# A change to a kernel

A Trainium2 kernel in raw Bass. Each change is traced through the code before it is run; then its result is given, and at the end why.

## The inputs

From the reference program:

~~~python
D_MODEL = 1024
BATCH = 1
SEQ = 1024
DEPTH = 1
MEM_LEN = 256
RMS_EPS = 1e-5
SSM_HEADS = 8
SSM_HEAD_DIM = 64
SSM_WIDTH = SSM_HEADS * SSM_HEAD_DIM
SSM_STATE = 128
SSM_GROUPS = 2
CONV_WIDTH = 4
CHUNK = 128
CONV_CH = SSM_WIDTH + 2 * SSM_GROUPS * SSM_STATE
ATTN_HEADS = 8
KV_HEADS = 2
Q_PER_KV = ATTN_HEADS // KV_HEADS
HEAD_DIM = 64
ATTN_WIDTH = ATTN_HEADS * HEAD_DIM
KV_WIDTH = KV_HEADS * HEAD_DIM
WINDOW = 128
BLOCK = WINDOW
QKV_COLS = ATTN_WIDTH + 2 * KV_WIDTH
MIX_WIDTH = SSM_WIDTH + ATTN_WIDTH
IN_COLS = SSM_WIDTH + CONV_CH + SSM_HEADS + QKV_COLS
REL_BUCKETS = 32
REL_MAX_DIST = 128
CROSS_HEADS = 4
CROSS_HEAD_DIM = 128
CROSS_WIDTH = CROSS_HEADS * CROSS_HEAD_DIM
N_EXPERTS = 32
TOP_K = 4
D_FF = D_MODEL
SWIGLU_ALPHA = 1.702
SWIGLU_LIMIT = 7.0
MOE_BLOCK = 128
kernel_name = "hybrid_ssd_swa_sink_t5_memxattn_moe"
_drawn_inputs = setup_inputs
def setup_inputs(seed: int = 0) -> dict:
    key = jax.random.key(seed)
    ks = iter(jax.random.split(key, 40))
    L = DEPTH
    f32 = jnp.float32
    def nrm(shape, scale):
        return jax.random.normal(next(ks), shape, f32) * scale
    def gain(shape):
        return 1.0 + nrm(shape, 0.05)
    dt0 = jnp.exp(jax.random.uniform(next(ks), (L, SSM_HEADS), f32)
                  * (math.log(0.1) - math.log(0.001)) + math.log(0.001))
    dt_bias = dt0 + jnp.log(-jnp.expm1(-dt0))
    a_log = jnp.log(jax.random.uniform(next(ks), (L, SSM_HEADS), f32, minval=1.0, maxval=16.0))
    return {
        "x": nrm((BATCH, SEQ, D_MODEL), 1.0),
        "mem": nrm((BATCH, MEM_LEN, D_MODEL), 1.0),
        "g_mix": gain((L, D_MODEL)),
        "w_in": nrm((L, D_MODEL, IN_COLS), D_MODEL ** -0.5),
        "b_qkv": nrm((L, QKV_COLS), 0.02),
        "conv_w": nrm((L, CONV_WIDTH, CONV_CH), CONV_WIDTH ** -0.5),
        "conv_b": nrm((L, CONV_CH), 0.02),
        "dt_bias": dt_bias,
        "a_log": a_log,
        "d_skip": gain((L, SSM_HEADS)),
        "g_ssm_out": gain((L, SSM_WIDTH)),
        "attn_sinks": nrm((L, ATTN_HEADS), 0.5),
        "rel_bias": nrm((REL_BUCKETS, ATTN_HEADS), 0.5),
        "w_out": nrm((L, MIX_WIDTH, D_MODEL), MIX_WIDTH ** -0.5),
        "b_out": nrm((L, D_MODEL), 0.02),
        "g_cross": gain((L, D_MODEL)),
        "g_mem": gain((L, D_MODEL)),
        "w_q_cross": nrm((L, D_MODEL, CROSS_WIDTH), D_MODEL ** -0.5),
        "w_kv_cross": nrm((L, D_MODEL, 2 * CROSS_WIDTH), D_MODEL ** -0.5),
        "w_o_cross": nrm((L, CROSS_WIDTH, D_MODEL), CROSS_WIDTH ** -0.5),
        "g_ffn": gain((L, D_MODEL)),
        "w_router": nrm((L, D_MODEL, N_EXPERTS), D_MODEL ** -0.5),
        "b_router": nrm((L, N_EXPERTS), 0.01),
        "w1": nrm((L, N_EXPERTS, D_MODEL, 2 * D_FF), D_MODEL ** -0.5),
        "b1": nrm((L, N_EXPERTS, 2 * D_FF), 0.01),
        "w2": nrm((L, N_EXPERTS, D_FF, D_MODEL), D_FF ** -0.5),
        "b2": nrm((L, N_EXPERTS, D_MODEL), 0.01),
        "g_final": gain((D_MODEL,)),
    }
def setup_inputs(seed=0):
    import zlib
    import numpy as np
    out = dict(_drawn_inputs(seed))
    spreads = {}
    factors = {'attn_sinks': 7.283, 'g_cross': 3.336, 'b1': 8.0, 'b2': 8.0}
    for name, (base, spread) in spreads.items():
        noise = np.random.default_rng([zlib.crc32(name.encode()), seed]).standard_normal(out[name].shape)
        drawn = base * np.exp(spread * noise) if base else spread * noise
        out[name] = jnp.asarray(drawn.astype(out[name].dtype))
    for name, factor in factors.items():
        out[name] = (out[name] * factor).astype(out[name].dtype)
    return out
~~~

## The kernel

This version passes the check below. Parts that the changes do not touch are left out, as marked.

~~~python
from contextlib import ExitStack
import math
import numpy as np
# ... lines 4 to 9 stand in the diff
ALU = mybir.AluOpType
ACT = mybir.ActivationFunctionType
AX_X = mybir.AxisListType.X
P = 128
D = 1024
SEQ = 1024
NT = SEQ // P
KD = D // P
# ... lines 18 to 20 left out
SH, SP_, SW = 8, 64, 512
# ... lines 22 to 29 left out
NE, TOPK = 32, 4
FF2 = 2048
ALPHA, LIMIT = 1.702, 7.0
PASS = 256
REGION = 1024
MAX_PASSES = NE + SEQ * TOPK // PASS
# ... lines 36 to 41 stand in the diff
        ctx.callback(self.give_back)
    def give_back(self):
        self.nc.clear_and_free_semaphores(list(self.made.values()))
        self.nc.all_engine_barrier()
    def __getitem__(self, name):
# ... lines 47 to 52 stand in the diff
    return ap.unsqueeze(1).to_broadcast([P, n, width])
def row_bcast(ap, n):
    return ap.partition_broadcast(P)
def rstd_of(pool, consts, out, mean_square, n, step, done, at):
    pool.tensor_tensor(out, mean_square, consts[:, 0, 0:n], ALU.add).then_inc(step, 1)
    pool.wait_ge(step, at)
    pool.tensor_tensor(out, out, consts[:, 1, 0:n], ALU.pow).then_inc(done, 1)
def mixer_stage(nc, a, h, scratch):
    with ExitStack() as ctx:
        sb = lambda n, s, d=F32: ctx.enter_context(nc.sbuf_tensor(n, s, d))
        s = Signals(nc, ctx, "mx")
        w_in = sb("w_in_sb", [P, KD, IN_COLS])
        w_out = sb("w_out_sb", [P, KD, D])
# ... lines 66 to 83 left out
        uT = sb("uT", [P, KD, P])
# ... lines 85 to 96 left out
        (draw, nabs, ex, w1p, rest, rw, lnw, dt, av, acs, nacs, ea, te, cd) = (d8[:, i, :] for i in range(14))
        stat = sb("stat", [P, 8])
        norm_c = sb("norm_c", [P, 2, 2])
        spare = sb("spare", [P, 2])
# ... lines 101 to 110 left out
        ps = [ctx.enter_context(nc.psum_tensor(f"mx_b{i}", [P, 512], F32)) for i in range(8)]
# ... lines 112 to 115 left out
        def _(sp):
# ... lines 117 to 125 left out
            for g in range(2):
                rows = w_out_d[SW + 256 * g:SW + 256 * (g + 1), :]
# ... lines 128 to 130 left out
        def _(pool):
# ... lines 132 to 141 left out
            def met():
                pool.tensor_tensor(spare[:, 1:2], norm_c[:, 0, 0:1], norm_c[:, 0, 0:1], ALU.add)
# ... lines 144 to 167 left out
        def _(act):
# ... lines 169 to 183 left out
            src = scratch["bias_rows"]
# ... lines 185 to 191 left out
            def met():
                act.activation(spare[:, 0:1], ident[:, 0:1], ACT.Copy)
# ... lines 194 to 359 left out
        def _(dve):
# ... lines 361 to 369 left out
            with dve.Fori(0, NT) as t:
# ... lines 371 to 390 left out
                dve.scalar_tensor_tensor(rest, w1p, -1.0, ex, ALU.add, ALU.subtract).then_inc(s["rest"], 1)
# ... lines 392 to 429 left out
                        dve.tensor_copy(cd[:, 0:4], ps[2][:, P - 1::P]).then_inc(s["last"], 1)
                        dve.tensor_copy(cd[:, 4:8], ps[3][:, P - 1::P]).then_inc(s["last"], 1)
# ... lines 432 to 463 left out
                dve.tensor_tensor(hd(xs[:, :]), hd(xs[:, :]), over_heads(d_skip, 8, SP_), ALU.mult).then_inc(s["skip"], 1)
                dve.wait_ge(s["yoff"], t + 1)
                dve.wait_ge(s["ea"], t + 1)
                dve.tensor_tensor(hd(y[:, :]), hd(ps[3][:, :]), over_heads(ea, 8, SP_), ALU.mult).then_inc(s["y0"], 1)
                dve.wait_ge(s["y0"], t + 1)
                dve.wait_ge(s["skip"], t + 1)
                dve.tensor_tensor(y[:, :], y[:, :], xs[:, :], ALU.add).then_inc(s["y1"], 1)
                dve.wait_ge(s["y1"], t + 1)
                dve.wait_ge(s["ydiag"], t + 1)
                dve.tensor_tensor(y[:, :], y[:, :], ps[2][:, :], ALU.add).then_inc(s["y2"], 1)
# ... lines 474 to 476 left out
                dve.tensor_tensor(hd(state[:, :]), hd(state[:, :]), over_heads(cd, 8, SP_), ALU.mult).then_inc(s["st_dec"], 1)
                dve.wait_ge(s["st_dec"], t + 1)
                dve.wait_ge(s["st_ps"], t + 1)
                dve.tensor_tensor(state[:, :], state[:, :], ps[0][:, :], ALU.add).then_inc(s["state"], 1)
                dve.wait_ge(s["rstd_g"], t + 1)
                dve.tensor_tensor(y2[:, :].rearrange("p (g n) -> p g n", g=2), y[:, :].rearrange("p (g n) -> p g n", g=2),
                                  over_heads(stat[:, 4:6], 2, 256), ALU.mult).then_inc(s["yn"], 1)
                dve.wait_ge(s["yT_ps"], t + 1)
                dve.tensor_tensor(catT[:, 0:4, :], ps[1][:, :].rearrange("p (c n) -> p c n", c=4),
                                  over_heads(g_ssm[:, :], 4, P), ALU.mult).then_inc(s["cat0"], 1)
                dve.wait_ge(s["mixed"], t + 1)
                dve.wait_ge(s["resid"], t + 1)
                for n in range(2):
                    hn = h[:, bass.ds(t, 1), 512 * n:512 * n + 512].rearrange("p a d -> p (a d)")
                    dve.tensor_tensor(hn, ps[6 + n][:, :], hn, ALU.add).then_inc(s["h1"], 1)
def cross_stage(nc, a, h, gates, plan_row, scratch):
    with ExitStack() as ctx:
        sb = lambda n, s, d=F32: ctx.enter_context(nc.sbuf_tensor(n, s, d))
        s = Signals(nc, ctx, "cx")
        w_kv = sb("w_kv_sb", [P, KD, 2 * XH * XD])
        w_q = sb("w_q_sb", [P, KD, XH * XD])
        w_o = sb("w_o_sb", [P, XH, D])
        w_r = sb("w_router_sb", [P, KD, NE])
        ident = sb("ident2", [P, P])
# ... lines 501 to 507 stand in the diff
        slots = sb("slots", [P, NT, TOPK], I32)
        zero_slots = sb("zero_slots", [P, NE * REGION // P, 2], I32)
        mem = sb("mem_rows", [P, 2, D])
        memT = sb("memT", [P, KD, MEM])
        kxT = sb("kxT", [P, XH, MEM])
        vx = sb("vx", [P, 2, XH * XD])
        stat = sb("stat2", [P, 12])
        norm_c = sb("norm_c2", [P, 2, 2])
        spare = sb("spare2", [P, 2])
        xn = sb("xn", [P, D])
        uT = sb("uT2", [P, KD, P])
# ... lines 519 to 524 left out
        rows = sb("moe_rows", [P, D])
# ... lines 526 to 539 left out
        (c_up, n_pass, n_cum, before, tmp, e_hot) = (pl[:, i, :] for i in range(6))
# ... lines 541 to 545 left out
        bias_all = sb("bias_all", [NE, FF2 + D])
        bias_parts = sb("bias_parts", [NE, 3, FF2 + D], BF16)
        ps = [ctx.enter_context(nc.psum_tensor(f"cx_b{i}", [P, 512], F32)) for i in range(8)]
        block = ctx.enter_context(nc.Block())
        c4 = lambda ap: ap.rearrange("p (c n) -> p c n", c=4)
        tile_of = lambda t: h[:, bass.ds(t, 1), :].rearrange("p a d -> p (a d)")
        @block.sync
        def _(sp):
            sp.dma_start(ident[:, :], a["c_ident"]).then_inc(s["consts"], 16)
            sp.dma_start(upper[:, :], a["c_upper"]).then_inc(s["consts"], 16)
            sp.dma_start(mem[:, :, :], a["mem"][0].rearrange("(m p) d -> p m d", p=P)).then_inc(s["mem"], 16)
            sp.dma_start(w_kv[:, :, :], a["w_kv_cross"][0].rearrange("(k p) n -> p k n", p=P)).then_inc(s["w_kv"], 16)
# ... lines 558 to 566 stand in the diff
            sp.wait_ge(s["bias_parts"], 5)
            sp.dma_start(scratch["bias_parts"].rearrange("e j n -> e (j n)"), bias_parts[:, :, :].rearrange("e j n -> e (j n)")).then_inc(s["parts_out"], 16)
            with sp.Fori(0, NT) as t:
                sp.wait_ge(s["rows"], t + 1)
                sp.dma_start(scratch["rows"][bass.ds(t * P, P), :], rows[:, :]).then_inc(s["rows_out"], 16)
            sp.wait_ge(s["rows_out"], 16 * NT)
            sp.wait_ge(s["parts_out"], 16)
            sp.wait_ge(s["plan"], 4)
            sp.dma_start(scratch["plan"], plan[0:MAX_PASSES + 1, :]).then_inc(s["plan_out"], 16)
            sp.wait_ge(s["plan_out"], 16)
            sp.dma_start(plan_row[0:1, :], scratch["plan"].rearrange("(a p) c -> a (p c)", a=1)).then_inc(s["plan_in"], 16)
            sp.wait_ge(s["plan_in"], 16)
        @block.gpsimd
        def _(pool):
# ... lines 581 to 585 left out
            pool.iota(iota_e[:, :], [[1, NE]], base=0, channel_multiplier=0, allow_small_or_imprecise_dtypes=True).then_inc(s["setup"], 1)
# ... lines 587 to 592 left out
            pool.dma_start(scratch["slot_table"].rearrange("(p f) a -> p (f a)", p=P), zero_slots[:, :, :].rearrange("p f a -> p (f a)")).then_inc(s["table_clear"], 16)
# ... lines 594 to 607 left out
        def _(act):
            act.wait_ge(s["mem"], 16)
            for m in range(2):
                act.activation((xn, rows)[m][:, :], mem[:, m, :], ACT.Square, scale=1 / 32, accum_out=stat[:, m:m + 1]).then_inc(s["mem_ss"], 1)
            act.wait_ge(s["mem_rstd"], 1)
            for m in range(2):
                act.activation(mem[:, m, :], mem[:, m, :], ACT.Copy, scale=stat[:, 2 + m:3 + m]).then_inc(s["mem_n"], 1)
            act.wait_ge(s["kx_ps"], 1)
            for n in range(2):
                act.activation(kxT[:, 2 * n:2 * n + 2, :], ps[2 + n][:, :].rearrange("p (c n) -> p c n", c=2), ACT.Copy).then_inc(s["kxT"], 1)
            def met():
                act.activation(spare[:, 0:1], ident[:, 0:1], ACT.Copy)
            with act.Fori(0, NT) as t:
                act.wait_ge(s["uTr"], 2 * t)
                met()
                act.activation(xn[:, :], tile_of(t), ACT.Square, scale=1 / 32, accum_out=stat[:, 4:5]).then_inc(s["ss"], 1)
                act.wait_ge(s["rstd"], t + 1)
                met()
                act.activation(xn[:, :], tile_of(t), ACT.Copy, scale=stat[:, 5:6]).then_inc(s["xn"], 1)
                act.wait_ge(s["q_ps"], t + 1)
                act.activation(q_tok[:, :], ps[2][:, :], ACT.Copy).then_inc(s["q_tok"], 1)
                act.wait_ge(s["qT_ps"], t + 1)
                act.activation(qT[:, :, :], c4(ps[3][:, :]), ACT.Copy).then_inc(s["qT"], 1)
                act.wait_ge(s["negm"], t + 1)
                for j in range(XH):
                    act.activation(pr[:, j, :], ps[4 + j // 2][:, MEM * (j % 2):MEM * (j % 2) + MEM], ACT.Exp, scale=XD ** -0.5,
                                   bias=sm[:, 1, j:j + 1], accum_out=sm[:, 2, j:j + 1]).then_inc(s["pexp"], 1)
                act.wait_ge(s["pT_ps"], t + 1)
                act.activation(pT[:, 0, :, :], c4(ps[6][:, :]), ACT.Copy).then_inc(s["pT0"], 1)
                act.wait_ge(s["oT_ps"], t + 1)
                act.activation(oT[:, :, :], c4(ps[2][:, :]), ACT.Copy).then_inc(s["oT"], 1)
                act.wait_ge(s["h2"], 2 * t + 2)
# ... lines 640 to 648 stand in the diff
        def _(pe):
            pe.wait_ge(s["consts"], 32)
            pe.wait_ge(s["mem_n"], 2)
# ... lines 652 to 659 left out
            for j in range(XH):
                for k in range(KD):
                    m = pe.matmul(ps[2 + j // 2][:, MEM * (j % 2):MEM * (j % 2) + MEM], w_kv[:, k, XD * j:XD * j + XD], memT[:, k, :],
                                  start=k == 0, stop=k == KD - 1)
# ... lines 664 to 673 left out
            with pe.Fori(0, NT) as t:
                pe.wait_ge(s["xn"], t + 1)
                pe.wait_ge(s["uTr"], 2 * t)
# ... lines 677 to 679 left out
                pe.wait_ge(s["uT"], 2 * t + 2)
# ... lines 681 to 702 left out
                for j in range(XH):
                    for half in range(2):
                        m = pe.matmul(ps[2][:, P * j:P * j + P], vx[:, half, XD * j:XD * j + XD], pT[:, half, j, :],
                                      start=half == 0, stop=half == 1)
# ... lines 707 to 712 left out
                m.then_inc(s["o_ps"], 1)
                pe.wait_ge(s["rows"], t + 1)
                for k in range(KD):
# ... lines 716 to 722 stand in the diff
                pe.wait_ge(s["mask_b"], t + 1)
                pe.matmul(ps[6][:, 0:NE], before_b[:, :], mask_b[:, :], start=True, stop=True).then_inc(s["rank_ps"], 1)
                pe.matmul(ps[7][:, 0:NE], ones_b[:, :], mask_b[:, :], start=True, stop=True).then_inc(s["count_ps"], 1)
        @block.vector
        def _(dve):
# ... lines 728 to 734 stand in the diff
                                      over_heads(gains[:, 0, 4 * n:4 * n + 4], 4, P), ALU.mult).then_inc(s["memT"], 1)
            dve.wait_ge(s["vx_ps"], 1)
            for half in range(2):
                dve.tensor_copy(vx[:, half, :], ps[4 + half][:, :]).then_inc(s["vx"], 1)
            dve.wait_ge(s["bias_all"], 32)
            dve.tensor_copy(bias_parts[:, 0, :], bias_all[:, :]).then_inc(s["bias_parts"], 1)
            for j in range(1, 3):
                dve.wait_ge(s["bias_parts"], 2 * j - 1)
                dve.tensor_tensor(bias_all[:, :], bias_all[:, :], bias_parts[:, j - 1, :],
                                  ALU.subtract).then_inc(s["bias_parts"], 1)
# ... lines 745 to 751 stand in the diff
                dve.wait_ge(s["xnT"], t + 1)
                for n in range(2):
                    dve.tensor_tensor(uT[:, 4 * n:4 * n + 4, :], c4(ps[n][:, :]), over_heads(gains[:, 1, 4 * n:4 * n + 4], 4, P),
                                      ALU.mult).then_inc(s["uT"], 1)
# ... lines 756 to 764 left out
                dve.tensor_tensor(pr[:, :, :], pr[:, :, :], over_heads(sm[:, 3, :], 4, MEM), ALU.mult).then_inc(s["probs"], 1)
                dve.wait_ge(s["pT_ps"], t + 1)
                dve.tensor_copy(pT[:, 1, :, :], c4(ps[7][:, :])).then_inc(s["pT1"], 1)
                dve.wait_ge(s["o_ps"], t + 1)
# ... lines 769 to 778 stand in the diff
                met()
                dve.max(mx[:, :], lg[:, :]).then_inc(s["mx"], 1)
                dve.wait_ge(s["mx"], t + 1)
                dve.tensor_scalar(stat[:, 8:9], mx[:, 0:1], -1.0, None, ALU.mult).then_inc(s["neg1"], 1)
# ... lines 783 to 786 left out
                dve.tensor_tensor(hot[:, :, :], repeated(iota_e[:, :], TOPK, NE), over_heads(ixf[:, :], TOPK, NE),
                                  ALU.is_equal).then_inc(s["hot"], 1)
                dve.wait_ge(s["hot"], t + 1)
                dve.tensor_reduce(mask[:, :], hot[:, :, :].rearrange("p j e -> p e j"), AX_X, ALU.add).then_inc(s["mask"], 1)
# ... lines 791 to 793 left out
                dve.reciprocal(stat[:, 10:11], stat[:, 9:10]).then_inc(s["rge"], 1)
# ... lines 795 to 798 left out
                dve.tensor_tensor(rank[:, :], ps[6][:, 0:NE], carry[:, :], ALU.add).then_inc(s["rank"], 1)
                dve.wait_ge(s["rank"], t + 1)
                dve.wait_ge(s["count_ps"], t + 1)
                dve.tensor_tensor(carry[:, :], ps[7][:, 0:NE], carry[:, :], ALU.add).then_inc(s["carry"], 1)
                dve.tensor_tensor(picked[:, :, :], hot[:, :, :], repeated(rank[:, :], TOPK, NE), ALU.mult).then_inc(s["picked"], 1)
                dve.wait_ge(s["picked"], t + 1)
                dve.tensor_reduce(rank4[:, :], picked[:, :, :], AX_X, ALU.add).then_inc(s["rank4"], 1)
                dve.wait_ge(s["rank4"], t + 1)
                dve.scalar_tensor_tensor(slot_f[:, :], ixf[:, :], float(REGION), rank4[:, :], ALU.mult, ALU.add).then_inc(s["slot_f"], 1)
                dve.wait_ge(s["slot_f"], t + 1)
                dve.tensor_copy(slots[:, bass.ds(t, 1), :].rearrange("p a j -> p (a j)"), slot_f[:, :]).then_inc(s["slots"], 1)
# ... lines 810 to 826 left out
            then(dve.tensor_scalar(expert, expert, float(NE - 1), None, ALU.min))
            then(dve.tensor_scalar(e_hot, iota_e[:, :], expert, None, ALU.is_equal))
            then(dve.tensor_tensor(tmp, e_hot, carry[:, :], ALU.mult))
            then(dve.tensor_reduce(count, tmp, AX_X, ALU.add))
            then(dve.tensor_tensor(nth, iota_i[:, :], first, ALU.subtract))
            then(dve.tensor_scalar(nth, nth, float(REGION // PASS - 1), 0.0, ALU.min, ALU.max))
            then(dve.scalar_tensor_tensor(rem, nth, -float(PASS), count, ALU.mult, ALU.add))
            then(dve.tensor_scalar(base, expert, float(REGION), None, ALU.mult))
            then(dve.scalar_tensor_tensor(base, nth, float(PASS), base, ALU.mult, ALU.add))
# ... lines 836 to 838 left out
            dve.tensor_copy(plan[:, 3:4], n_cum[:, NE - 1:NE]).then_inc(s["plan"], 1)
def expert_stage(nc, a, plan_row, scratch):
# ... lines 841 to 861 stand in the diff
        ps_u = ctx.enter_context(nc.psum_tensor("ex_u", [P, 4, P], F32))
        ps_y = [[ctx.enter_context(nc.psum_tensor(f"ex_y{b}{n}", [P, 512], F32)) for n in range(2)] for b in range(2)]
# ... lines 864 to 916 stand in the diff
                pool.wait_ge(s["out_idx"], 16 * i + 16)
                pool.wait_ge(s["y_left"], 2 * i + 2)
                met()
# ... lines 920 to 963 stand in the diff
                for c in range(FCH):
                    hidden(i, c, nb)
# ... lines 966 to 1053 stand in the diff
        s = Signals(nc, ctx, "cb")
        got = [sb(f"expert_rows{i}", [P, TOPK, D]) for i in range(3)]
        junk = sb("junk", [P, D])
        res = [sb(f"result{i}", [P, D]) for i in range(2)]
        g_fin = sb("g_final_sb", [P, D])
        stat = sb("stat4", [P, 2 * NT])
# ... lines 1060 to 1070 left out
        def _(dve):
            for t in range(NT):
                dve.wait_ge(s[f"got{t % 3}"], 16 * (t // 3 + 1))
                for j in range(TOPK):
                    if j:
                        dve.wait_ge(s["summed"], TOPK * t + j)
                    dve.scalar_tensor_tensor(h[:, t, :], got[t % 3][:, j, :], gates[:, t, j:j + 1], h[:, t, :],
                                             ALU.mult, ALU.add).then_inc(s["summed"], 1)
                dve.wait_ge(s["rstd"], t + 1)
                dve.wait_ge(s["g_fin"], 16)
                if t >= 2:
                    dve.wait_ge(s[f"stored{t % 2}"], 16 * (t // 2))
# ... lines 1083 to 1085 left out
        def _(act):
            for t in range(NT):
                act.wait_ge(s["summed"], TOPK * t + TOPK)
                act.activation(junk[:, :], h[:, t, :], ACT.Square, scale=1 / 32, accum_out=stat[:, 2 * t:2 * t + 1]).then_inc(s["ss"], 1)
        @block.sync
        def _(sp):
            sp.dma_start(g_fin[:, :], a["g_final"].partition_broadcast(P)).then_inc(s["g_fin"], 16)
            def load(t):
                sp.dma_start(got[t % 3][:, :, :], scratch["y"][TOPK * P * t:TOPK * P * (t + 1), :].rearrange(
                    "(p j) d -> p j d", j=TOPK)).then_inc(s[f"got{t % 3}"], 16)
# ... lines 1096 to 1105 left out
def build_program(nc, a, out):
    with ExitStack() as ctx:
        sb = lambda n, s, d=F32: ctx.enter_context(nc.sbuf_tensor(n, s, d))
# ... lines 1109 to 1112 left out
        scratch = {
# ... lines 1114 to 1151 left out
~~~

## The check

Each version is built for the chip and then run in the instruction-level simulator with its race detector on. The run must end, and the outputs must be finite and agree with the reference within bounds. A version can fail by a data race, a semaphore race, a deadlock, NaN or inf, wrong values, a read of memory that it has not written, or a refusal by the build. The simulator fills memory that was never written with NaN and refuses most reads of bytes that still belong to an earlier tile.

## Change 1, to the kernel above

~~~diff
--- before.py
+++ after.py
@@ -4,6 +4,7 @@
 import concourse.bass as bass
 from concourse import mybir
 F32 = mybir.dt.float32
+F32R = mybir.dt.float32r
 BF16 = mybir.dt.bfloat16
 I32 = mybir.dt.int32
 U32 = mybir.dt.uint32
@@ -36,6 +37,7 @@
 FCH = 4
 FW = FF2 // FCH
 GK = FW // 2 // P
+RING = 3
 class Signals:
     def __init__(self, nc, ctx, stage):
         self.nc, self.stage, self.made = nc, stage, {}
@@ -47,6 +49,8 @@
         if name not in self.made:
             self.made[name] = self.nc.alloc_semaphore(f"{self.stage}_{name}")
         return self.made[name]
+def is_first(i):
+    return isinstance(i, int) and i == 0
 def over_heads(ap, n, width):
     return ap.unsqueeze(2).to_broadcast([P, n, width])
 def repeated(ap, n, width):
@@ -501,7 +505,8 @@
         upper = sb("upper2", [P, P])
         before_b = sb("before_b", [P, P], BF16)
         ones_b = sb("ones_b", [P, P], BF16)
-        gains = sb("gains", [P, 3, KD])
+        gains = sb("gains", [P, 2, KD])
+        g_ffn = sb("g_ffn_sb", [P, D])
         b_r = sb("b_router_sb", [P, NE])
         iota_e = sb("iota_e", [P, NE])
         entry = sb("slot_entries", [P, NT, TOPK, 2], I32)
@@ -558,9 +563,10 @@
             sp.dma_start(w_q[:, :, :], a["w_q_cross"][0].rearrange("(k p) n -> p k n", p=P)).then_inc(s["w_q"], 16)
             sp.dma_start(w_o[:, :, :], a["w_o_cross"][0].rearrange("(k p) n -> p k n", p=P)).then_inc(s["w_o"], 16)
             with nc.allow_non_contiguous_dma("gains on partitions"):
-                for i, n in enumerate(["g_mem", "g_cross", "g_ffn"]):
+                for i, n in enumerate(["g_mem", "g_cross"]):
                     sp.dma_start(gains[:, i, :], a[n].rearrange("a (k p) -> p (a k)", p=P)).then_inc(s["gains"], 16)
                 sp.dma_start(w_r[:, :, :], a["w_router"][0].rearrange("(k p) n -> p k n", p=P)).then_inc(s["w_r"], 16)
+            sp.dma_start(g_ffn[:, :], a["g_ffn"][0, :].partition_broadcast(P)).then_inc(s["w_r"], 16)
             sp.dma_start(b_r[:, :], a["b_router"][0, :].partition_broadcast(P)).then_inc(s["w_r"], 16)
             sp.dma_start(bias_all[:, 0:FF2], a["b1"][0]).then_inc(s["bias_all"], 16)
             sp.dma_start(bias_all[:, FF2:], a["b2"][0]).then_inc(s["bias_all"], 16)
@@ -640,9 +646,6 @@
                 act.wait_ge(s["rows_out"], 16 * t)
                 met()
                 act.activation(rows[:, :], tile_of(t), ACT.Square, scale=1 / 32, accum_out=stat[:, 6:7]).then_inc(s["ss2"], 1)
-                act.wait_ge(s["rstd2"], t + 1)
-                met()
-                act.activation(rows[:, :], tile_of(t), ACT.Copy, scale=stat[:, 7:8]).then_inc(s["rows"], 1)
                 act.wait_ge(s["neg1"], t + 1)
                 act.activation(ge[:, :], mx[:, 0:TOPK], ACT.Exp, bias=stat[:, 8:9], accum_out=stat[:, 9:10]).then_inc(s["ge"], 1)
         @block.tensor
@@ -716,7 +719,7 @@
                     m = pe.transpose(ps[k // 4][:, P * (k % 4):P * (k % 4) + P], rows[:, P * k:P * k + P], ident[:, :])
                 m.then_inc(s["rowsT"], 1)
                 pe.wait_ge(s["uTr"], 2 * t + 2)
-                pe.wait_ge(s["w_r"], 32)
+                pe.wait_ge(s["w_r"], 48)
                 for k in range(KD):
                     m = pe.matmul(ps[3][:, 0:NE], uT[:, k, :], w_r[:, k, :], start=k == 0, stop=k == KD - 1)
                 m.then_inc(s["lg_ps"], 1)
@@ -728,7 +731,7 @@
             dve.wait_ge(s["consts"], 32)
             dve.tensor_tensor(before_b[:, :], upper[:, :], ident[:, :], ALU.subtract).then_inc(s["before"], 1)
             dve.wait_ge(s["memT_ps"], 1)
-            dve.wait_ge(s["gains"], 48)
+            dve.wait_ge(s["gains"], 32)
             for m in range(2):
                 for n in range(2):
                     dve.tensor_tensor(memT[:, 4 * n:4 * n + 4, P * m:P * m + P], c4(ps[2 * m + n][:, :]),
@@ -745,7 +748,7 @@
                 dve.wait_ge(s["bias_parts"], 2 * j)
                 dve.tensor_copy(bias_parts[:, j, :], bias_all[:, :]).then_inc(s["bias_parts"], 1)
             dve.wait_ge(s["setup"], 11)
-            dve.wait_ge(s["w_r"], 32)
+            dve.wait_ge(s["w_r"], 48)
             def met():
                 dve.memset(spare[:, 1:2], 0.0)
             with dve.Fori(0, NT) as t:
@@ -769,10 +772,11 @@
                 for n in range(2):
                     hn = h[:, bass.ds(t, 1), 512 * n:512 * n + 512].rearrange("p a d -> p (a d)")
                     dve.tensor_tensor(hn, ps[4 + n][:, :], hn, ALU.add).then_inc(s["h2"], 1)
+                dve.wait_ge(s["rstd2"], t + 1)
+                dve.scalar_tensor_tensor(rows[:, :], tile_of(t), stat[:, 7:8], g_ffn[:, :], ALU.mult, ALU.mult).then_inc(s["rows"], 1)
                 dve.wait_ge(s["rowsT"], t + 1)
                 for n in range(2):
-                    dve.tensor_tensor(uT[:, 4 * n:4 * n + 4, :], c4(ps[n][:, :]), over_heads(gains[:, 2, 4 * n:4 * n + 4], 4, P),
-                                      ALU.mult).then_inc(s["uTr"], 1)
+                    dve.tensor_copy(uT[:, 4 * n:4 * n + 4, :], c4(ps[n][:, :])).then_inc(s["uTr"], 1)
                 dve.wait_ge(s["lg_ps"], t + 1)
                 dve.tensor_tensor(lg[:, :], ps[3][:, 0:NE], b_r[:, :], ALU.add).then_inc(s["lg"], 1)
                 dve.wait_ge(s["lg"], t + 1)
@@ -841,21 +845,21 @@
     with ExitStack() as ctx:
         sb = lambda n, s, d=F32: ctx.enter_context(nc.sbuf_tensor(n, s, d))
         s = Signals(nc, ctx, "ex")
-        w1 = sb("w1_sb", [P, FCH, KD, FW])
-        w2 = sb("w2_sb", [P, FCH, GK, D])
+        raw = sb("raw_pieces", [P, RING, KD // 2 * FW])
+        w1 = sb("w1_parts", [P, 2, 2, KD, FW], F32R)
+        w2 = sb("w2_parts", [P, 2, 2, GK, D], F32R)
         ident = sb("ident3", [P, P])
-        g_ffn = sb("g_ffn_sb", [P, KD])
         bias3 = sb("bias3", [3, FF2 + D], BF16)
         ones3 = sb("ones3", [3, P], BF16)
         idx = sb("row_index", [P, 2, 2], I32)
         out_idx = sb("out_index", [P, 2, 2], I32)
         spare = sb("spare3", [P, 2])
         got = sb("gathered", [P, 2, D])
-        uT = sb("uT3", [P, 2, KD, P])
+        uT = sb("uT3", [P, 2, 2, KD, P], F32R)
         glu = sb("glu", [P, 2, FW // 2])
         sig = sb("sig", [P, 2, FW // 2])
         lin = sb("lin", [P, 2, FW // 2])
-        actT = sb("actT", [P, 2, GK, P])
+        actT = sb("actT", [P, 2, 2, GK, P], F32R)
         y = sb("y_rows", [P, 2, D])
         ps_h = [ctx.enter_context(nc.psum_tensor(f"ex_h{b}", [P, FW], F32)) for b in range(2)]
         ps_g = ctx.enter_context(nc.psum_tensor("ex_g", [P, 2, GK, P], F32))
@@ -864,53 +868,80 @@
         block = ctx.enter_context(nc.Block())
         w1_v = a["w1"][0].rearrange("e (k p) f -> e p k f", p=P)
         w2_v = a["w2"][0].rearrange("e (c k p) d -> e p c k d", k=GK, p=P)
+        pieces = [("w1", 0, 0), ("w1", 0, 1)]
+        for c in range(1, FCH):
+            pieces += [("w1", c, 0), ("w1", c, 1), ("w2", c - 1, 0)]
+        pieces += [("w2", FCH - 1, 0)]
+        NQ = len(pieces)
+        place = {piece: q for q, piece in enumerate(pieces)}
+        def split_count(i, *piece):
+            return i * NQ + (place[piece] + 1)
+        def slots_at(first_slot):
+            return scratch["slot_table"][bass.ds(first_slot, PASS), :].rearrange("(b p) a -> p b a", p=P)
         def passes(eng):
             return eng.value_load(plan_row[0:1, 3:4], min_val=1, max_val=MAX_PASSES)
-        def slots_at(first_slot):
-            return scratch["slot_table"][bass.ds(first_slot, PASS), :].rearrange("(b p) a -> p b a", p=P)
         def plan_of(eng, i, what, most):
             return eng.value_load(plan_row[0:1, bass.ds(i * 4 + what, 1)], min_val=0, max_val=most)
+        def each_pass(eng, n, body):
+            body(0)
+            with eng.Fori(1, n) as i:
+                body(i)
+        def by_blocks(eng, body):
+            def choose(i):
+                two = plan_of(eng, i, 2, 1)
+                with eng.If(two > 0):
+                    body(i, 2)
+                with eng.Else():
+                    body(i, 1)
+            return choose
         @block.sync
         def _(sp):
+            def load(e, q):
+                kind, c, half = pieces[q]
+                if kind == "w1":
+                    src = w1_v[bass.ds(e, 1), :, 4 * half:4 * half + 4, FW * c:FW * c + FW].rearrange("a p k f -> (a p) k f")
+                else:
+                    src = w2_v[bass.ds(e, 1), :, c, :, :].rearrange("a p k d -> (a p) k d")
+                sp.dma_start(raw[:, q % RING, :].rearrange("p (k f) -> p k f", f=src.shape[-1]), src).then_inc(s[f"raw_{q % RING}"], 16)
+            def body(i):
+                e = plan_of(sp, i, 0, NE - 1)
+                for q in range(NQ):
+                    if q >= RING or not is_first(i):
+                        sp.wait_ge(s["split"], i * NQ + (q - RING + 1))
+                    load(e, q)
             sp.dma_start(ident[:, :], a["c_ident"]).then_inc(s["consts"], 16)
-            with nc.allow_non_contiguous_dma("gains on partitions"):
-                sp.dma_start(g_ffn[:, :], a["g_ffn"].rearrange("a (k p) -> p (a k)", p=P)).then_inc(s["consts"], 16)
             n = passes(sp)
-            with sp.Fori(0, n) as i:
-                e = plan_of(sp, i, 0, NE - 1)
-                for c in range(FCH):
-                    if c == FCH - 1:
-                        sp.wait_ge(s["bias_used"], i)
-                        sp.dma_start(bias3[:, :], scratch["bias_parts"][bass.ds(e, 1), :, :].rearrange("a j n -> (a j) n")).then_inc(s["bias3"], 16)
-                    sp.wait_ge(s[f"done_{c}"] if c < FCH - 1 else s["bias_used"], i)
-                    sp.dma_start(w1[:, c, :, :], w1_v[bass.ds(e, 1), :, :, FW * c:FW * c + FW].rearrange("a p k f -> (a p) k f")).then_inc(s[f"w1_{c}"], 16)
-                    sp.dma_start(w2[:, c, :, :], w2_v[bass.ds(e, 1), :, c, :, :].rearrange("a p k d -> (a p) k d")).then_inc(s[f"w2_{c}"], 16)
+            each_pass(sp, n, body)
+            e = plan_of(sp, n, 0, NE - 1)
+            sp.wait_ge(s["split"], n * NQ)
+            for q in range(2):
+                load(e, q)
         @block.gpsimd
         def _(pool):
-            pool.memset(ones3[:, :], 1.0).then_inc(s["ones3"], 1)
+            pool.memset(ones3[:, :], 1.0).then_inc(s["cleared"], 1)
+            pool.memset(spare[:, :], 0.0).then_inc(s["cleared"], 1)
+            pool.memset(y[:, :, :], 0.0).then_inc(s["cleared"], 1)
+            pool.wait_ge(s["cleared"], 3)
             def met():
                 pool.tensor_tensor(spare[:, 0:1], spare[:, 1:2], spare[:, 1:2], ALU.add).then_inc(s["met"], 1)
-            pool.memset(spare[:, :], 0.0).then_inc(s["ones3"], 1)
-            pool.wait_ge(s["ones3"], 2)
-            n = passes(pool)
             def gather(i, mets):
                 first_slot = plan_of(pool, i, 1, NE * REGION - PASS)
-                pool.wait_ge(s["uT_ps"], 4 * i)
+                if not is_first(i):
+                    pool.wait_ge(s["uT_ps"], 4 * i)
                 with nc.allow_non_contiguous_dma("256 row numbers"):
                     pool.dma_start(idx[:, :, :], slots_at(first_slot)).then_inc(s["idx"], 16)
-                if mets is not None:
+                if not is_first(i):
                     pool.wait_ge(s["met"], mets)
                 pool.wait_ge(s["idx"], 16 * i + 16)
                 met()
                 for b in range(2):
                     pool.indirect_dma_start(got[:, b, :], None, scratch["rows"],
                                             bass.IndirectOffsetOnAxis(ap=idx[:, b, 0:1], axis=0)).then_inc(s["got"], 16)
-            pool.memset(y[:, :, :], 0.0).then_inc(s["ones3"], 1)
-            gather(0, None)
-            with pool.Fori(0, n) as i:
+            def body(i):
                 gather(i + 1, 2 * i + 1)
                 first_slot = plan_of(pool, i, 1, NE * REGION - PASS)
-                pool.wait_ge(s["stored"], 32 * i)
+                if not is_first(i):
+                    pool.wait_ge(s["stored"], 32 * i)
                 with nc.allow_non_contiguous_dma("256 row numbers"):
                     pool.dma_start(out_idx[:, :, :], slots_at(first_slot)).then_inc(s["out_idx"], 16)
                 pool.wait_ge(s["met"], 2 * i + 2)
@@ -920,44 +951,51 @@
                 for b in range(2):
                     pool.indirect_dma_start(scratch["y"], bass.IndirectOffsetOnAxis(ap=out_idx[:, b, 1:2], axis=0), y[:, b, :], None,
                                             bounds_check=SEQ * TOPK - 1, oob_is_err=False).then_inc(s["stored"], 16)
+            gather(0, None)
+            n = passes(pool)
+            each_pass(pool, n, body)
             pool.wait_ge(s["stored"], 32 * n)
         @block.tensor
         def _(pe):
+            def product(ps, lhsT, rhs, start):
+                pe.matmul(ps, lhsT[0], rhs[0], start=start, stop=False)
+                pe.matmul(ps, lhsT[0], rhs[1], start=False, stop=False)
+                pe.matmul(ps, lhsT[1], rhs[0], start=False, stop=False)
             def row_transposes(i, r):
                 if r == 0:
                     pe.wait_ge(s["got"], 32 * i + 32)
-                pe.wait_ge(s["uT"], 4 * i + r)
+                if r or not is_first(i):
+                    pe.wait_ge(s["uT"], 4 * i + r)
                 for k in range(4):
                     m = pe.transpose(ps_u[:, k, :], got[:, r // 2, P * (4 * (r % 2) + k):P * (4 * (r % 2) + k) + P], ident[:, :])
                 m.then_inc(s["uT_ps"], 1)
             def hidden(i, c, nb):
-                pe.wait_ge(s[f"w1_{c}"], 16 * i + 16)
-                if c == 0:
-                    pe.wait_ge(s["uT"], 4 * i + 4)
-                    pe.wait_ge(s["bias3"], 16 * i + 16)
                 for b in range(nb):
+                    if c == 0:
+                        pe.wait_ge(s["uT"], 4 * i + 2 * b + 2)
                     for k in range(KD):
-                        pe.matmul(ps_h[b][:, :], uT[:, b, k, :], w1[:, c, k, :], start=k == 0, stop=False)
+                        if b == 0 and k % 4 == 0:
+                            pe.wait_ge(s["split"], split_count(i, "w1", c, k // 4))
+                        product(ps_h[b][:, :], [uT[:, j, b, k, :] for j in range(2)], [w1[:, c % 2, j, k, :] for j in range(2)], k == 0)
+                    if b == 0 and c == 0:
+                        pe.wait_ge(s["bias3"], 16 * i + 16)
                     m = pe.matmul(ps_h[b][:, :], ones3[:, :], bias3[:, FW * c:FW * c + FW], start=False, stop=True)
                     m.then_inc(s["h"], 1 if nb == 2 else 2)
-            def out(i, c, b, n, last):
-                for k in range(GK):
-                    m = pe.matmul(ps_y[b][n][:, :], actT[:, b, k, :], w2[:, c, k, 512 * n:512 * n + 512],
-                                  start=c == 0 and k == 0, stop=False)
-                if c == FCH - 1:
-                    m = pe.matmul(ps_y[b][n][:, :], ones3[:, :], bias3[:, FF2 + 512 * n:FF2 + 512 * n + 512], start=False, stop=True)
-                    if last:
-                        m.then_inc(s["bias_used"], 1)
-                elif last:
-                    m.then_inc(s[f"done_{c}"], 1)
-            def step_out(i, c, nb, between=None):
-                pe.wait_ge(s["actT"], 4 * i + c + 1)
-                pe.wait_ge(s[f"w2_{c}"], 16 * i + 16)
-                if c == 0:
+            def out(i, c, nb, between=None):
+                pe.wait_ge(s["actT"], 4 * i + (c + 1))
+                pe.wait_ge(s["split"], split_count(i, "w2", c, 0))
+                if c == 0 and not is_first(i):
                     pe.wait_ge(s["y_left"], 2 * i)
                 for n in range(2):
                     for b in range(nb):
-                        out(i, c, b, n, last=(n, b) == (1, nb - 1))
+                        for k in range(GK):
+                            cols = slice(512 * n, 512 * n + 512)
+                            product(ps_y[b][n][:, :], [actT[:, j, b, k, :] for j in range(2)], [w2[:, c % 2, j, k, cols] for j in range(2)],
+                                    c == 0 and k == 0)
+                        if c == FCH - 1:
+                            m = pe.matmul(ps_y[b][n][:, :], ones3[:, :], bias3[:, FF2 + 512 * n:FF2 + 512 * n + 512], start=False, stop=True)
+                            if (n, b) == (1, nb - 1):
+                                m.then_inc(s["out"], 1)
                     if n == 0 and between:
                         between()
             def body(i, nb):
@@ -966,88 +1004,144 @@
                     if c == FCH - 1:
                         row_transposes(i + 1, 0)
                     if c:
-                        step_out(i, c - 1, nb)
+                        out(i, c - 1, nb)
                     if c == FCH - 1:
                         row_transposes(i + 1, 1)
-                    pe.wait_ge(s["act"], 8 * i + 2 * c + 2)
+                    pe.wait_ge(s["act"], 8 * i + (2 * c + 2))
                     for b in range(nb):
                         for k in range(GK):
                             m = pe.transpose(ps_g[:, b, k, :], lin[:, b, P * k:P * k + P], ident[:, :])
                     m.then_inc(s["gT"], 1)
                 row_transposes(i + 1, 2)
-                step_out(i, FCH - 1, nb, lambda: row_transposes(i + 1, 3))
-            pe.wait_ge(s["consts"], 32)
-            pe.wait_ge(s["ones3"], 2)
+                out(i, FCH - 1, nb, lambda: row_transposes(i + 1, 3))
+            pe.wait_ge(s["consts"], 16)
+            pe.wait_ge(s["cleared"], 3)
             for r in range(4):
                 row_transposes(0, r)
             n = passes(pe)
-            with pe.Fori(0, n) as i:
-                two = plan_of(pe, i, 2, 1)
-                with pe.If(two > 0):
-                    body(i, 2)
-                with pe.Else():
-                    body(i, 1)
+            each_pass(pe, n, by_blocks(pe, body))
+            pe.wait_ge(s["bias3"], 16 * n + 16)
         @block.scalar
         def _(act):
+            def bias_in(i):
+                act.dma_start(bias3[:, :], scratch["bias_parts"][bass.ds(plan_of(act, i, 0, NE - 1), 1), :, :].rearrange(
+                    "a j n -> (a j) n")).then_inc(s["bias3"], 16)
+            def rounded(i, *piece):
+                kind, c, half = piece
+                q = place[piece]
+                act.wait_ge(s[f"raw_{q % RING}"], 16 * (NQ // RING) * i + 16 * (q // RING + 1))
+                if kind == "w1":
+                    if c >= 2 or not is_first(i):
+                        act.wait_ge(s["h"], 8 * i + (2 * c - 2))
+                    dst = w1[:, c % 2, 0, 4 * half:4 * half + 4, :].rearrange("p k f -> p (k f)")
+                else:
+                    if c >= 2 or not is_first(i):
+                        act.wait_ge(s["gT"], 4 * i + c)
+                    dst = w2[:, c % 2, 0, :, :].rearrange("p k f -> p (k f)")
+                act.activation(dst, raw[:, q % RING, :], ACT.Copy).then_inc(s["rounded"], 1)
+            def rows_rounded(i, r):
+                act.wait_ge(s["uT_ps"], 4 * i + (r + 1))
+                k = 4 * (r % 2)
+                act.activation(uT[:, 0, r // 2, k:k + 4, :].rearrange("p k n -> p (k n)"), ps_u[:, :, :].rearrange("p k n -> p (k n)"),
+                               ACT.Copy).then_inc(s["uT_rounded"], 1)
             def body(i, nb):
                 for c in range(FCH):
+                    if c < FCH - 1:
+                        rounded(i, "w1", c + 1, 0)
+                        rounded(i, "w1", c + 1, 1)
+                    else:
+                        rounded(i, "w2", c, 0)
+                        rounded(i + 1, "w1", 0, 0)
                     for b in range(nb):
-                        act.wait_ge(s["glu"], 8 * i + 2 * c + (b + 1 if nb == 2 else 2))
+                        act.wait_ge(s["glu"], 8 * i + (2 * c + (b + 1 if nb == 2 else 2)))
                         act.activation(sig[:, b, :], glu[:, b, :], ACT.Sigmoid, scale=ALPHA).then_inc(s["sig"], 1 if nb == 2 else 2)
-                    act.wait_ge(s["gT"], 4 * i + c + 1)
-                    act.activation(actT[:, 0:nb, :, :].rearrange("p b k n -> p (b k n)"),
-                                   ps_g[:, 0:nb, :, :].rearrange("p b k n -> p (b k n)"), ACT.Copy).then_inc(s["actT"], 1)
-                act.wait_ge(s["bias_used"], i + 1)
-                act.wait_ge(s["stored"], 32 * i)
+                    if c < FCH - 1:
+                        rounded(i, "w2", c, 0)
+                    else:
+                        rows_rounded(i + 1, 0)
+                        rows_rounded(i + 1, 1)
+                    act.wait_ge(s["gT"], 4 * i + (c + 1))
+                    act.activation(actT[:, 0, 0:nb, :, :].rearrange("p b k n -> p (b k n)"),
+                                   ps_g[:, 0:nb, :, :].rearrange("p b k n -> p (b k n)"), ACT.Copy).then_inc(s["actT_rounded"], 1)
+                rows_rounded(i + 1, 2)
+                rows_rounded(i + 1, 3)
+                rounded(i + 1, "w1", 0, 1)
+                act.wait_ge(s["out"], i + 1)
+                if not is_first(i):
+                    act.wait_ge(s["stored"], 32 * i)
                 for b in range(nb):
                     m = act.activation(y[:, b, 0:512], ps_y[b][0][:, :], ACT.Copy)
                 m.then_inc(s["y_left"], 1)
-            act.wait_ge(s["ones3"], 3)
+                bias_in(i + 1)
+            act.wait_ge(s["cleared"], 3)
+            bias_in(0)
+            rounded(0, "w1", 0, 0)
+            rounded(0, "w1", 0, 1)
+            for r in range(4):
+                rows_rounded(0, r)
             n = passes(act)
-            with act.Fori(0, n) as i:
-                two = plan_of(act, i, 2, 1)
-                with act.If(two > 0):
-                    body(i, 2)
-                with act.Else():
-                    body(i, 1)
+            each_pass(act, n, by_blocks(act, body))
         @block.vector
         def _(dve):
-            def rows_out(i, r):
-                dve.wait_ge(s["uT_ps"], 4 * i + r + 1)
+            def rest(i, *piece):
+                kind, c, half = piece
+                q = place[piece]
+                dve.wait_ge(s["rounded"], split_count(i, *piece))
+                if kind == "w1":
+                    part = [w1[:, c % 2, j, 4 * half:4 * half + 4, :].rearrange("p k f -> p (k f)") for j in range(2)]
+                else:
+                    part = [w2[:, c % 2, j, :, :].rearrange("p k f -> p (k f)") for j in range(2)]
+                dve.tensor_tensor(part[1], raw[:, q % RING, :], part[0].bitcast(F32), ALU.subtract).then_inc(s["split"], 1)
+            def rows_rest(i, r):
+                dve.wait_ge(s["uT_rounded"], 4 * i + (r + 1))
                 k = 4 * (r % 2)
-                dve.tensor_tensor(uT[:, r // 2, k:k + 4, :], ps_u[:, :, :], over_heads(g_ffn[:, k:k + 4], 4, P),
-                                  ALU.mult).then_inc(s["uT"], 1)
+                dve.tensor_tensor(uT[:, 1, r // 2, k:k + 4, :], ps_u[:, :, :], uT[:, 0, r // 2, k:k + 4, :].bitcast(F32),
+                                  ALU.subtract).then_inc(s["uT"], 1)
+            def gated(i, c, b, nb):
+                inc = 1 if nb == 2 else 2
+                at = 8 * i + (2 * c + (b + 1 if nb == 2 else 2))
+                dve.wait_ge(s["h"], at)
+                dve.tensor_scalar(glu[:, b, :], ps_h[b][:, 0::2], LIMIT, None, ALU.min).then_inc(s["glu"], inc)
+                dve.tensor_scalar(lin[:, b, :], ps_h[b][:, 1::2], LIMIT, -LIMIT, ALU.min, ALU.max).then_inc(s["lin"], inc)
+                dve.wait_ge(s["lin"], at)
+                dve.scalar_tensor_tensor(lin[:, b, :], lin[:, b, :], 1.0, glu[:, b, :], ALU.add, ALU.mult).then_inc(s["lin_glu"], inc)
+                dve.wait_ge(s["lin_glu"], at)
+                dve.wait_ge(s["sig"], at)
+                dve.tensor_tensor(lin[:, b, :], lin[:, b, :], sig[:, b, :], ALU.mult).then_inc(s["act"], inc)
             def body(i, nb):
-                inc = 1 if nb == 2 else 2
                 for c in range(FCH):
+                    if c < FCH - 1:
+                        rest(i, "w1", c + 1, 0)
+                        rest(i, "w1", c + 1, 1)
+                    else:
+                        rest(i, "w2", c, 0)
+                        rest(i + 1, "w1", 0, 0)
                     for b in range(nb):
-                        at = 8 * i + 2 * c + (b + 1 if nb == 2 else 2)
-                        dve.wait_ge(s["h"], at)
-                        dve.tensor_scalar(glu[:, b, :], ps_h[b][:, 0::2], LIMIT, None, ALU.min).then_inc(s["glu"], inc)
-                        dve.tensor_scalar(lin[:, b, :], ps_h[b][:, 1::2], LIMIT, -LIMIT, ALU.min, ALU.max).then_inc(s["lin"], inc)
-                        dve.wait_ge(s["lin"], at)
-                        dve.scalar_tensor_tensor(lin[:, b, :], lin[:, b, :], 1.0, glu[:, b, :], ALU.add, ALU.mult).then_inc(s["lin_glu"], inc)
-                        dve.wait_ge(s["lin_glu"], at)
-                        dve.wait_ge(s["sig"], at)
-                        dve.tensor_tensor(lin[:, b, :], lin[:, b, :], sig[:, b, :], ALU.mult).then_inc(s["act"], inc)
-                for r in range(4):
-                    rows_out(i + 1, r)
-                dve.wait_ge(s["bias_used"], i + 1)
-                dve.wait_ge(s["stored"], 32 * i)
+                        gated(i, c, b, nb)
+                    if c < FCH - 1:
+                        rest(i, "w2", c, 0)
+                    else:
+                        rows_rest(i + 1, 0)
+                        rows_rest(i + 1, 1)
+                    dve.wait_ge(s["actT_rounded"], 4 * i + (c + 1))
+                    dve.tensor_tensor(actT[:, 1, 0:nb, :, :].rearrange("p b k n -> p (b k n)"), ps_g[:, 0:nb, :, :].rearrange("p b k n -> p (b k n)"),
+                                      actT[:, 0, 0:nb, :, :].rearrange("p b k n -> p (b k n)").bitcast(F32), ALU.subtract).then_inc(s["actT"], 1)
+                rows_rest(i + 1, 2)
+                rows_rest(i + 1, 3)
+                rest(i + 1, "w1", 0, 1)
+                dve.wait_ge(s["out"], i + 1)
+                if not is_first(i):
+                    dve.wait_ge(s["stored"], 32 * i)
                 for b in range(nb):
                     m = dve.tensor_copy(y[:, b, 512:D], ps_y[b][1][:, :])
                 m.then_inc(s["y_left"], 1)
-            dve.wait_ge(s["consts"], 32)
-            dve.wait_ge(s["ones3"], 3)
+            dve.wait_ge(s["cleared"], 3)
+            rest(0, "w1", 0, 0)
+            rest(0, "w1", 0, 1)
             for r in range(4):
-                rows_out(0, r)
+                rows_rest(0, r)
             n = passes(dve)
-            with dve.Fori(0, n) as i:
-                two = plan_of(dve, i, 2, 1)
-                with dve.If(two > 0):
-                    body(i, 2)
-                with dve.Else():
-                    body(i, 1)
+            each_pass(dve, n, by_blocks(dve, body))
 def combine_stage(nc, a, h, gates, scratch, out):
     with ExitStack() as ctx:
         sb = lambda n, s, d=F32: ctx.enter_context(nc.sbuf_tensor(n, s, d))
~~~

### Trace

1. The diff, in order.
   - New names `F32R`, `RING = 3`, `is_first`.
   - Cross stage: `gains` shrinks to 2 rows and `g_ffn` [P, D] is added. The `gains` count goes 48 to 32, `w_r` 32 to 48. `rows` is now written by a DVE `scalar_tensor_tensor`, and ACT loses its `rstd2` wait and its copy. `uT` becomes a plain copy.
   - Expert stage buffers: `raw` ring of 3; `w1`, `w2`, `uT`, `actT` as two F32R parts.
   - Expert stage control: `pieces`, first pass unrolled by `each_pass`, SP loads, Pool gathers, PE three-term products, ACT `rounded`, DVE `rest`, `bias3` DMA moved to ACT, semaphores `cleared`, `out`, `split`, `rounded`, `raw_*`.

2. Counts in the cross stage. `gains` gets two DMAs, 32. `w_r` gets `w_r`, `g_ffn` and `b_r`, 48, awaited in full by PE and DVE before first use. No partial count is used.

3. Can the DVE write of `rows` collide? ACT's Square writes `rows` after `rows_out` 16t, so the previous store has ended. The DVE write waits `rstd2` t+1, which by name and the earlier pattern follows `ss2`; the Pool lines are left out. The last PE transposes precede `uTr` 2t, awaited by ACT at the top of the trip. SP and PE wait `rows` t+1. ACT no longer waits `rstd2` itself, but `neg1` t+1 comes later on DVE, so Square of t+1 cannot overtake the readers of `stat[:, 6:8]` or `rows`. Ordered.

4. Is the gain applied once everywhere? The stored rows now hold (h·rstd)·g. The router `uT` is a bare copy and the expert stage no longer multiplies by `g_ffn`. Once in each path.

5. Space in the expert stage, bytes per partition: `raw` 24576, `w1` 65536, `w2` 32768, `ident` 512, `bias3` 6144, `ones3` 256, indices and spare 40, `got` 8192, `uT` 16384, `glu`/`sig`/`lin` 6144, `actT` 4096, `y` 8192: 172840. With `h` 32768, `gates` 128 and `plan_row` 784 that is 206520. The Trainium skill's SBUF page leaves about 208 KiB, 212992. It fits on these tensors. PSUM: 2 + 1 + 1 + 4 = 8 banks, unchanged.

6. Piece order. `NQ` = 2 + 9 + 1 = 12, divisible by 3. Places: w1(0) 0,1; w1(1) 2,3; w2(0) 4; w1(2) 5,6; w2(1) 7; w1(3) 8,9; w2(2) 10; w2(3) 11. ACT rounds 0,1 in the prologue; 2,3,4 in c=0; 5,6,7; 8,9,10; then 11 and next 0; then next 1. DVE's `rest` has the same order, so `rounded` and `split` count pieces exactly.

7. Ring reuse. SP waits `split` 12i + q − 2 for q: q=3 needs 1 (piece 0). Pass 1, q=0 needs 10 (piece 9, same slot 0). DVE's split of a piece follows ACT's rounding, so both readers have ended. The raw wait is 64i + 16(q//3+1): q=11 gives 64i+64, the fourth fill of slot 2. One DMA per slot is in flight, so no count is met early. After the loop SP waits 12n and loads pieces 0 and 1 for pass n, which the last bodies consume; `plan_row` has row n, at most 48 of 49.

8. Is `w1` overwritten while PE reads? c=2 waits `h` 8i+2, the end of hidden(0), same half. c=3 waits 8i+4. The next pass c=0 waits 8(i+1)−2 = 8i+6, end of hidden(2); c=1 waits 8(i+1), end of hidden(3). With `nb` 1 the increment is 2, so totals agree. The skill's TensorE page says matmuls complete in program order, which covers both blocks. In pass 0, c=1 uses a virgin half.

9. And `w2`? `gT` 4i+c follows out(c−2). For c=0, i=1: 4, after out(2) of pass 0. For c=1, i=1: 5, after out(3) of pass 0. Each was the last reader of its half.

10. `uT` and `ps_u`. Transposes (i+1, 0) sit after hidden(i, 3), and ACT waits `uT_ps` before writing part 0. DVE waits `uT_rounded`, then subtracts and increments `uT`; PE waits 4i+r before refilling `ps_u`, so ACT, DVE and PE take turns on that bank. `hidden` at c=0 waits 4i+2, then 4i+4 for block 1. `ps_g` likewise: ACT copies, DVE follows `actT_rounded`, and out(c) waits `actT` before the next transposes.

11. Could the engines lock in c=3? PE: hidden(3), row 0, out(2), row 1 (needs `uT` r=0), `act`, transposes, row 2, out(3) with row 3 between. ACT: piece 11, next piece 0, sigmoids, rows 0 and 1, `gT`, `actT` part 0, rows 2 and 3, next piece 1, `out`. DVE mirrors it. Row 1 needs the gated work of hidden(3) and row 0; row 3 needs row 2, issued before out(3). SP's next q=0 needs piece 9, q=1 piece 10, both past. No cycle appears.

12. Tail of a pass. `out` rises once on the last bias matmul; ACT and DVE wait i+1, then `stored` 32i for `y`. `bias_in(i+1)` follows ACT's `out` wait, so every reader of `bias3` has ended. PE waits 16i+16, and 16n+16 at the close. `y_left` rises 2 per pass, matching 2i on PE and 2i+2 on Pool. In pass 0, `cleared` 3 covers the `y` memset.

13. Pool: `met` is 1 after gather(0). Body 0 waits 1, 2 and leaves 3; body 1 waits 3, 4. Gather(i+1) waits `uT_ps` 4i+4, so `got` and `idx` are free.

14. Operand legality and values. Both matmul operands are F32R, written by ACT or DVE as F32R, and each DVE subtract has at most one PSUM input. Bitcasts keep 4 bytes. Each product adds hi·hi, hi·lo and lo·hi; `start` is set only on the first matmul of a group, the bf16 bias matmul closes it, and each group owns its bank. The lost lo·lo term is tiny. The Trainium skill does not say how much F32R rounds.

15. `lin`, `sig`, `glu`: DVE's rewrite waits for `h` of the next chunk, which PE issues after transposing `lin`; ACT has passed `gT`, which needs `act`, before rewriting `sig`.

16. Weighing: no fault was found. The riskiest access is the rounding of the next pass's `w1` pieces into halves PE still uses; `act.wait_ge(s["h"], 8 * i + (2 * c - 2))` closes it. What remains is builder treatment of F32R and the unseen allocations. The forecast is a pass.

Verdict before the run: it passes the check (chance of passing: 82 in 100).

### Result

The version passed the check.

## Why change 1 passed

A near version failed with a semaphore race:

~~~text
SemaphoreRace: Pool (I-4137) clears semaphore 114:ex_bias3 from 528 to 0 but is not ordered after these increments of it, which may then land after it:
  Activation (I-3563) (incremented it to 528)
~~~

From that version to this one:

~~~diff
--- before.py
+++ after.py
@@ -897,8 +897,6 @@
         @block.sync
         def _(sp):
-            def load(i, e, q):
+            def load(e, q):
                 kind, c, half = pieces[q]
-                if q >= RING or not is_first(i):
-                    sp.wait_ge(s["split"], i * NQ + (q - RING + 1))
                 if kind == "w1":
                     src = w1_v[bass.ds(e, 1), :, 4 * half:4 * half + 4, FW * c:FW * c + FW].rearrange("a p k f -> (a p) k f")
@@ -909,11 +907,14 @@
                 e = plan_of(sp, i, 0, NE - 1)
                 for q in range(NQ):
-                    load(i, e, q)
+                    if q >= RING or not is_first(i):
+                        sp.wait_ge(s["split"], i * NQ + (q - RING + 1))
+                    load(e, q)
             sp.dma_start(ident[:, :], a["c_ident"]).then_inc(s["consts"], 16)
             n = passes(sp)
             each_pass(sp, n, body)
             e = plan_of(sp, n, 0, NE - 1)
+            sp.wait_ge(s["split"], n * NQ)
             for q in range(2):
-                load(n, e, q)
+                load(e, q)
         @block.gpsimd
         def _(pool):
@@ -1018,5 +1019,7 @@
             for r in range(4):
                 row_transposes(0, r)
-            each_pass(pe, passes(pe), by_blocks(pe, body))
+            n = passes(pe)
+            each_pass(pe, n, by_blocks(pe, body))
+            pe.wait_ge(s["bias3"], 16 * n + 16)
         @block.scalar
         def _(act):
~~~

The fragile place is the tail of the expert stage. ACT's body ends with `bias_in(i + 1)`, so the last pass issues a bias DMA for pass n, which never runs. The only wait on `bias3` inside the loop, in `hidden`, is `pe.wait_ge(s["bias3"], 16 * i + 16)`; at i = n−1 it asks for 16n. The extra DMA raises `bias3` to 16n+16.

In the near version no printed wait asks for that value. The message gives it as 528, so n = 32, and the last loop wait was 512. `give_back` clears the semaphores made by the stage, and the checker found the Pool clear unordered after Activation's DMA increment.

Here `pe.wait_ge(s["bias3"], 16 * n + 16)` holds PE until the DMA has completed, so the clear comes after it. The rule is in the message: a clear must be ordered after every earlier increment of the semaphore. The Trainium skill's DMA page adds that only the full count means all data landed, so issuing the DMA on ACT is not completion.

The other run-ahead transfers already have waits. ACT's `rounded(i + 1, "w1", 0, 0)` and `rounded(i + 1, "w1", 0, 1)` await the two extra weight loads, and PE's `row_transposes(i + 1, 0)` awaits the extra gather.

On a chip. No chip run of this version is shown, and a pass in the simulator leaves that open.

The trace in hindsight. Step 12 came nearest: it recorded "PE waits 16i+16, and 16n+16 at the close". It did not say that `bias_in(n)` has no other waiter, nor that `give_back` clears the semaphore, so the decisive reason is missing. Step 16 named the `w1` rounding as riskiest, not this tail. Step 3 leaned on left-out Pool lines for `rstd2`, and step 5 summed `h`, `gates` and `plan_row`, whose allocations are left out. The pass settles for the simulator the doubts over builder treatment of F32R and over unseen allocations.

To carry over. When a loop issues a DMA for the next pass ahead of time, check that the one issued in the last pass is awaited at its full count by some engine before the stage clears its semaphores.
